# A change to a kernel

A Trainium2 kernel in raw Bass. Each change is traced through the code before it is run; then its result is given, and at the end why.

## The inputs

From the reference program:

~~~python
D_MODEL = 1024
BATCH = 1
SEQ = 256
DEPTH = 1
SSM_GROUP = 16
SSM_STATE = 64
SSM_WIDTH = D_MODEL // 2
SSM_GROUPS = SSM_WIDTH // SSM_GROUP
HEAD_DIM = 64
N_HEADS = D_MODEL // HEAD_DIM
N_KV = N_HEADS // 4
HPG = N_HEADS // N_KV
ATTN_WIDTH = N_HEADS * HEAD_DIM
KV_WIDTH = N_KV * HEAD_DIM
CMP_BLOCK = 32
CMP_STRIDE = 16
CMP_HIDDEN = 4 * HEAD_DIM
SLC_BLOCK = 64
SLC_TOPK = 16
WINDOW = 512
Q_CHUNK = 64
FORCED_SCORE = 1e4
IN_WIDTH = ATTN_WIDTH + 6 * KV_WIDTH + 3 * N_HEADS + SSM_WIDTH + 2 * D_MODEL
N_GROUPS = 4
EXP_PER_GROUP = 8
N_EXPERTS = N_GROUPS * EXP_PER_GROUP
TOPK_IN_GROUP = 2
D_EXPERT = D_MODEL // 4
MOE_BLOCK = 128
EPS = 1e-6
NEG = -1e30
GRID_W = 64
CTX_LEN = 256
NA_HEADS = 8
NA_WIN_R = 8
NA_WIN_C = 16
GQA_HEADS = 8
GQA_KV_HEADS = 2
Q_BLOCK = 128
ROPE_THETA = 10000.0
N_EXPERTS_2 = 32
TOP_K = 4
D_FF = D_MODEL
SWIGLU_LIMIT = 7.0
SWIGLU_ALPHA = 1.702
EXPERT_BLOCK = 128
NORM_EPS = 1e-6
NA_WIDTH = NA_HEADS * HEAD_DIM
IN_COLS = sum(IN_SPLITS)
def setup_inputs(seed=0):
    out = dict(first_inputs(seed))
    for name, value in second_inputs(seed + 1).items():
        if name != "x":
            out[name + "_2"] = value
    return out
def setup_inputs(seed=0):
    import zlib
    import numpy as np
    out = dict(_drawn_inputs(seed))
    spreads = {}
    factors = {'ada_b': 2.86,
     'norm1_g': 8.0,
     'ssm_lam_re': 8.0,
     'ssm_lam_im': 3.211,
     'ssm_log_dt': 3.302,
     'ssm_b_re': 4.525,
     'ssm_b_im': 6.224,
     'ssm_c_re': 5.281,
     'ssm_c_im': 4.282,
     'nsa_cmp_pos': 8.0,
     'norm2_g': 2.701,
     'moe_b_group': 8.0,
     'moe_b_expert': 7.041,
     'g_pre_mix_2': 2.766,
     'g_post_ffn_2': 4.008,
     'rpb_2': 4.691,
     'g_qnorm_2': 4.212,
     'g_knorm_2': 6.384,
     'b_router_2': 3.074,
     'b_gu_2': 8.0,
     'b_dn_2': 8.0}
    for name, (base, spread) in spreads.items():
        noise = np.random.default_rng([zlib.crc32(name.encode()), seed]).standard_normal(out[name].shape)
        drawn = base * np.exp(spread * noise) if base else spread * noise
        out[name] = __import__('jax').numpy.asarray(drawn.astype(out[name].dtype))
    for name, factor in factors.items():
        out[name] = (out[name] * factor).astype(out[name].dtype)
    return out
~~~

## The kernel

This version passes the check below. Parts that the changes do not touch are left out, as marked.

~~~python
from contextlib import ExitStack
import numpy as np
import concourse.bass as bass
from concourse import mybir
F32 = mybir.dt.float32
BF16 = mybir.dt.bfloat16
I32 = mybir.dt.int32
ALU = mybir.AluOpType
ACT = mybir.ActivationFunctionType
AX = mybir.AxisListType
P = 128
T = 256
D = 1024
KD = D // P
TT = T // P
HD = 64
NCMP = 15
EPS = 1e-6
NEG = -1e30
E = 32
# ... lines 21 to 30 left out
def constants():
    p = np.arange(P)
    parts = {}
    parts["ident"] = np.eye(P)
    parts["ones"] = np.ones((P, P))
# ... lines 36 to 60 left out
    at, cols = 0, []
    for name, a in parts.items():
        CONST[name] = (at, a.shape[1])
        at += a.shape[1]
        cols.append(a)
    return np.ascontiguousarray(np.concatenate(cols, 1).astype(np.float32))
# ... lines 67 to 74 left out
def tiles(I):
    dense = np.empty((len(DENSE), P, SLOT), np.float32)
    for i, (name, at, rows, n) in enumerate(DENSE):
# ... lines 78 to 83 left out
def packed(I):
# ... lines 85 to 97 left out
    for n, name in enumerate(("ssm_c_re", "ssm_c_im")):
        c = I[name].reshape(4, P, 64).transpose(1, 0, 2)
        ssm[:, 512 * n:512 * n + 512] = np.concatenate([c, c], 2).reshape(P, 512)
    for n, name in enumerate(("ssm_b_re", "ssm_b_im")):
# ... lines 102 to 110 left out
class Counts:
    def __init__(self, known):
        self.known, self.names, self.values, self.n = known, {}, {}, {}
    def mark(self, sem, key):
        name = self.names[id(sem)]
        assert (name, key) not in self.values, (name, key)
        self.n[name] = self.values[name, key] = self.n.get(name, 0) + 1
        return 1
    def nth(self, sem, key):
        return 1 if self.known is None else self.known[self.names[id(sem)], key]
def program(nc, A, const, ssm, tables, out, known):
    counts = Counts(known)
    mark, nth = counts.mark, counts.nth
    with ExitStack() as ctx:
        def sb(name, shape, dt=F32):
            return ctx.enter_context(nc.sbuf_tensor(name, shape, dt))
        def sem(name):
            return ctx.enter_context(nc.semaphore(name))
# ... lines 129 to 133 left out
        def cst(name, a=None, b=None):
            at, n = CONST[name]
            return K[:, at + (a or 0):at + (n if b is None else b)]
        packs = K[:, NCONST:NCONST + 3 * P].rearrange("p (a b) -> p a b", b=P)
        ring = sb("ring", [P, RING, SLOT])
        xT = sb("xT", [P, KD, T])
        hT = sb("hT", [P, KD, 2 * T])
        hN = sb("hN", [P, TT, D])
        cols = sb("cols", [P, 3, P])
# ... lines 143 to 155 left out
        rstd = sb("rstd", [P, 2 * T])
        rows = rstd[:, T:2 * T]
        ARENA = 16100
        arena = sb("arena", [P, ARENA])
        ps = ctx.enter_context(nc.psum_tensor("ps", [P, 8, 512], F32))
# ... lines 161 to 170 left out
        xtok = hflat[:, 0:TT * D].rearrange("p (t h c) -> p t h c", h=2, c=512)
        grow = hflat[:, 2048:3072].rearrange("p (h c) -> p h c", c=512)
        junk = hflat[:, 3072:4096].rearrange("p (h c) -> p h c", c=512)
        scaled = xT[:, :, :].rearrange("p a b -> p (a b)").rearrange("p (t h c) -> p t h c", h=2, c=512)
# ... lines 175 to 212 left out
        blocks = [[hT[:, 4 * kv + c // 4, T + (c % 4) * 64:T + (c % 4 + 1) * 64] for c in range(16)] for kv in range(2)]
        bd = carve(0, 2, 4 * P)
        cR = carve(1024, 2, 4 * P)
        bR = carve(2048, 2, 256)
        bbuf = carve(2560, 2, 256)
        LA = Lay(s_at)
        Eb = [LA(1024), LA(1024)]
        PT = [LA(1024), LA(1024)]
        sgl = LA(2, 2, T)
        mgd = hN[:, :, :].rearrange("p a b -> p (a b)").rearrange("p (k t) -> p k t", t=T)
        ctxN = hflat[:, 0:TT * D].rearrange("p (a b) -> p a b", b=D)
        yS = LA(4, T)
# ... lines 225 to 230 stand in the diff
        qbT = L2(4, T)
        kbT = L2(2, 2 * T)
        vN = L2(4, 512)
        vbN = L2(4, P)
        o2 = L2(KD, T)
        at2 = L2.at
        E2 = [L2(1024), L2(1024)]
        PT2 = [L2(1024), L2(1024)]
        nab2 = L2(8, T)
        L3 = Lay(at2)
        qbN = L3(TT, 512)
# ... lines 242 to 245 left out
        M = Lay()
# ... lines 247 to 273 left out
        crow = M(4, E)
# ... lines 275 to 278 left out
        def chunk(key, src, *shape):
            chunks.append((key, src, shape))
# ... lines 281 to 291 left out
        for i, (n, c, at) in enumerate(IN1):
# ... lines 293 to 330 left out
        for i, (key, _, _) in enumerate(chunks):
            index[key] = i if i < n1 else front2_at + i - n1
# ... lines 333 to 337 left out
        def weights(eng, key):
            i = index[key]
            eng.wait_ge(full[i % RING], 16 * (i // RING + 1))
            return slot_ap(i, chunks[i if i < n1 else i - front2_at + n1][2])
        def load(sp, key, i, src, shape):
# ... lines 343 to 352 left out
        filled = signal("psum_filled")
        emptied = signal("psum_emptied")
        vemptied = signal("psum_emptied_by_vector")
        madeV = signal("made_by_vector")
        madeA = signal("made_by_scalar")
# ... lines 358 to 377 left out
        block = ctx.enter_context(nc.Block())
        pending = [0]
        def mm(*a, start, stop, **k):
            ins = nc.tensor.matmul(*a, start=start, stop=stop, **k)
            if pending[0] and start and not stop:
                ins.then_inc(freed, pending[0])
                pending[0] = 0
            return ins
        @block.sync
        def _(sp):
            sp.dma_start(K[:, :], const[:, :]).then_inc(const_in, 16)
            for i in range(n1):
                key, src, shape = chunks[i]
                load(sp, key, i, src, shape)
                if key == ("u", 0):
# ... lines 393 to 407 left out
            for i in range(n1, len(chunks)):
                key, src, shape = chunks[i]
                at = index[key]
# ... lines 411 to 416 left out
            def load_moe2(e, wait):
                for j in range(12):
# ... lines 419 to 423 left out
                    else:
                        src = A["w_dn_2"][bass.ds(e, 1), (j - 8) * 256:(j - 7) * 256, :].rearrange("e (k p) c -> p (e k) c", p=P)
                        sp.dma_start(slot_ap(i, (2, D)), src).then_inc(full[i % RING], 16)
# ... lines 427 to 442 left out
        def _(g):
            g.wait_ge(madeA, nth(madeA, "cols"))
            for kv in range(2):
                g.wait_ge(emptied, nth(emptied, ("p1", 6 + kv)))
                for c in range(16):
# ... lines 448 to 450 left out
                    last = nc.gpsimd.tensor_scalar(b[:, 0:60].rearrange("p (g n) -> p g n", n=NCMP), src,
                                                   cols[:, 0, 72 + 16 * kv + c:73 + 16 * kv + c], None, ALU.add)
# ... lines 453 to 476 left out
        def _(pe):
            ident = cst("ident")
            ones = cst("ones")
            def occupy(bank, n, add=False):
                zeros = cst("before", 0, 1).bitcast(BF16)[:, 0:1].broadcast_to([P, 512])
                for _ in range(n):
                    nc.tensor.matmul(ps[:, bank, :], cst("ident", 0, 64).bitcast(BF16), zeros, start=not add, stop=not add,
                                     skip_group_check=True)
# ... lines 485 to 489 left out
            last.then_inc(filled, mark(filled, "cols"))
# ... lines 491 to 495 left out
            def sumsq(key, bank, sq, n=T):
                pe.wait_ge(madeA, nth(madeA, ("sq", key)))
                for k in range(KD):
                    last = mm(ps[:, bank, 0:n], ones, sq[:, k, :], start=k == 0, stop=k == KD - 1)
                last.then_inc(filled, mark(filled, ("ss", key)))
# ... lines 501 to 749 left out
            def router(n, c):
# ... lines 751 to 756 left out
                pe.wait_ge(madeA, nth(madeA, ("sq", n, c)))
# ... lines 758 to 811 left out
            for c in range(4):
                b = 2 * ((c + 1) % 2)
                if c >= 2:
                    pe.wait_ge(madeV, nth(madeV, ("mgd", c - 2)))
# ... lines 816 to 831 left out
            pe.wait_ge(madeV, nth(madeV, ("mgd", 2)))
            for c in range(4):
                w = weights(pe, ("wo", c))
                for m in range(2):
                    for k in range(KD):
                        if c == 0 and m == 0 and k == 6:
                            pe.wait_ge(madeV, nth(madeV, ("mgd", 3)))
# ... lines 839 to 845 left out
            def moe_front(n):
                router_turn(n)
                for j, bank in enumerate((0, 2, 3, 4)):
                    tt, q = j // 2, j % 2
                    for k in range(4):
                        last = transpose(ps[:, bank, k * P:(k + 1) * P], xT[:, 4 * q + k, tt * P:(tt + 1) * P])
                last.then_inc(filled, mark(filled, ("hN", n)))
                if n == 2:
                    for k in range(KD):
                        last = mm(ps[:, 5 + k // 4, (k % 4) * P:(k % 4 + 1) * P], gain[:, 0, k:k + 1].broadcast_to([P, P]), ident,
# ... lines 856 to 859 left out
                occupy(7, 13 if n == 1 else 3)
                pe.wait_ge(madeV, nth(madeV, ("chosen", n)))
                for tt in range(TT):
                    mm(ps[:, 1, 256 + tt * E:256 + (tt + 1) * E], cst("before"), Am[:, tt, :], start=True, stop=tt == 0)
                    if tt == 1:
                        mm(ps[:, 1, 256 + E:256 + 2 * E], ones, Am[:, 0, :], start=False, stop=True)
                for tt in range(TT):
                    last = mm(ps[0:1, 1, 384:384 + E], ones[:, 0:1], Am[:, tt, :], start=tt == 0, stop=tt == 1)
# ... lines 868 to 923 left out
            def down_group(it, u, s):
                w = [group_tile(it, u, 8 + x, (2, D)) for x in range(4)]
# ... lines 926 to 931 left out
            def rows2(e, j):
                i = moe2_at + j
                pe.wait_ge(full[i % RING], e * 16 + 16 * (i // RING + 1))
                return slot_ap(i, (2, D))
            def hidden2(e, u, s, xs):
                for n in range(2):
                    for r in range(2):
                        mm(ps[64 * r:64 * r + 64, 1 + n, :], esel16[u][0:96], bias16[0:96, n * D + r * 512:n * D + (r + 1) * 512],
# ... lines 940 to 961 left out
            def hidden_strips(e, u, s, xs):
                for n in range(2):
                    for x in range(4):
                        mm(ps[32 * x:32 * x + 32, 1 + n, 0:256], esel16[u][0:96, 0:MORE],
                           bias16[0:96, n * D + x * 256:n * D + (x + 1) * 256], start=True, stop=False)
# ... lines 967 to 983 left out
            def moe1():
                s, x = S[1, "first"], S[1, "more"]
                def further(it, u, p, q, b):
                    occupy(7, 6, True)
# ... lines 988 to 990 left out
                    occupy(7, 7, True)
# ... lines 992 to 995 left out
                    occupy(7, 4, True)
# ... lines 997 to 1027 left out
            def moe2():
                s, x = S[2, "first"], S[2, "more"]
                def further(it, u, e, q, b):
                    occupy(7, 9, True)
# ... lines 1032 to 1034 left out
                    occupy(7, 4, True)
                    pe.wait_ge(x["xs"], q + 1)
                    hidden_strips(e, u, x, xsM)
                    occupy(7, 7, True)
# ... lines 1039 to 1070 left out
                occupy(7, 10, True)
                pe.wait_ge(madeV, nth(madeV, ("tables", 2)))
                run_experts(pe, 2, further, first, begin)
                pe.wait_ge(s["ys"], E + 1)
                pe.wait_ge(s["spread"], E + 1)
                scatter(s, ysF, ohtF[1])
            moe_front(1)
            moe1()
            last = mm(ps[:, 0, 0:1], ones, csil[:, 0:1], start=True, stop=True)
            last.then_inc(filled, mark(filled, "moe1"))
            def context_turn(tt, bank):
                for k in range(KD):
                    last = transpose(ps[:, bank + k // 4, (k % 4) * P:(k % 4 + 1) * P], ctxN[:, tt, k * P:(k + 1) * P])
                last.then_inc(filled, mark(filled, ("ctx", tt)))
            pe.wait_ge(madeA, nth(madeA, "ctx rows"))
# ... lines 1086 to 1098 stand in the diff
                if g >= 4:
                    pe.wait_ge(emptied, nth(emptied, ("p2", g - 4)))
                turn2[0] += 1
                return g % 4, g
            def fill2(outs):
                b, g = bank2()
                if g == 1:
                    pe.wait_ge(madeA, nth(madeA, "hctx"))
                for o, lhs, rhs in outs:
                    for k in range(KD):
                        if g == 0 and k % 2 == 0:
                            pe.wait_ge(madeA, nth(madeA, ("h2", k // 2)))
                        last = mm(o(b), lhs(k), rhs(k), start=k == 0, stop=k == KD - 1)
                last.then_inc(filled, mark(filled, ("p2", g)))
            w = weights(pe, ("kvb2", 0))
# ... lines 1114 to 1117 left out
            for c in range(2):
                w = weights(pe, ("qb2", c))
# ... lines 1120 to 1122 left out
            for c in range(2):
                w = weights(pe, ("ka2", c))
# ... lines 1125 to 1127 left out
            for c in range(2):
                w = weights(pe, ("va2", c))
# ... lines 1130 to 1133 left out
            for c in range(2):
                w = weights(pe, ("qa2", c))
# ... lines 1136 to 1154 left out
            def post_squares(c):
                pe.wait_ge(madeA, nth(madeA, ("sq", "post", c)))
                for k in (2 * c, 2 * c + 1):
                    last = mm(ps[:, 0, 0:T], ones, hT[:, k, T:2 * T], start=k == 0, stop=k == KD - 1)
# ... lines 1159 to 1161 left out
            for c in range(4):
# ... lines 1163 to 1165 left out
                if c % 2 == 0:
                    oo = [weights(pe, ("oo" + x, c // 2)) for x in "ab"]
                for n in range(2):
                    for m in range(2):
                        mc = (c % 2) * 2 + m
                        for k in range(4):
                            last = mm(ps[:, b + n, m * T:(m + 1) * T], oo[n][:, k, mc * P:(mc + 1) * P], o2[:, 4 * n + k, :],
# ... lines 1173 to 1176 left out
            for c in range(4):
                w = weights(pe, ("w_o2", c))
                for m in range(2):
                    for k in range(KD):
                        if c == 0 and m == 0 and k == 6:
                            pe.wait_ge(madeV, nth(madeV, ("mgd2", 3)))
                        last = mm(ps[:, 4 + c, m * T:(m + 1) * T], w[:, k, m * P:(m + 1) * P], mgd[:, k, :],
# ... lines 1184 to 1189 left out
            occupy(6, 17)
# ... lines 1191 to 1195 left out
            last = mm(ps[:, 0, 0:1], ones, csil[:, 0:1], start=True, stop=True)
            last.then_inc(filled, mark(filled, "moe2"))
        @block.scalar
        def _(act_):
            a = nc.scalar.activation
            act_.dma_start(hN[:, :, :], A["x"].rearrange("(a p) d -> p a d", p=P)).then_inc(xin, 16)
            def copy(dst, src, scale=1.0):
                return a(dst, src, ACT.Copy, scale=scale)
            def sqrt(key, dst):
                act_.wait_ge(madeV, nth(madeV, ("var", key)))
                a(dst, dst, ACT.Sqrt).then_inc(madeA, mark(madeA, ("std", key)))
            def square(key, src):
                a(hT[:, :, T:2 * T], src, ACT.Square).then_inc(madeA, mark(madeA, ("sq", key)))
# ... lines 1209 to 1214 left out
            act_.wait_ge(filled, nth(filled, "cols"))
            copy(cols[:, :, :].rearrange("p a b -> p (a b)"), ps[:, 0, 0:3 * P])
            act_.drain()
            a(csil[:, :], cols[:, 0, 104:128], ACT.Sigmoid).then_inc(madeA, mark(madeA, "cols"))
            a(small[:, 0, :], cols[:, 2, 32:48], ACT.Exp).then_inc(madeA, mark(madeA, "dt"))
            act_.wait_ge(filled, nth(filled, "x"))
            for tt in range(TT):
                for q in range(2):
                    last = copy(xT[:, 4 * q:4 * q + 4, tt * P:(tt + 1) * P], ps[:, (1, 4)[tt] + q, :].rearrange("p (k t) -> p k t", t=P))
            act_.drain()
            square("n1", xT[:, :, :])
            act_.wait_ge(madeV, nth(madeV, "angle"))
            a(small[:, 4, :], small[:, 1, :], ACT.Exp)
            a(small[:, 5, :], small[:, 3, :], ACT.Sin, scale=SIN2PI)
            a(small[:, 6, :], small[:, 3, :], ACT.Sin, scale=SIN2PI / 2).then_inc(madeA, mark(madeA, "trig"))
            sqrt("n1", rstd[:, 0:T])
# ... lines 1231 to 1253 left out
            for k in range(5, KD):
                last = a(hT[:, k, 0:T], hT[:, k, 0:T], ACT.Identity, scale=gain[:, 0, k:k + 1], bias=mod1[:, k:k + 1])
# ... lines 1256 to 1272 left out
            def sines():
# ... lines 1274 to 1279 left out
                a(tabs[j % 2][:, 1, :], fr[j % 2], ACT.Sin, scale=SIN2PI)
                a(tabs[j % 2][:, 0, :], fr[j % 2], ACT.Sin, scale=SIN2PI / 2)
                act_.drain()
                a(tabs[j % 2][:, 0, :], tabs[j % 2][:, 0, :], ACT.Square).then_inc(madeA, mark(madeA, ("sin", j)))
                nsin[0] += 1
            two = lambda v: v.rearrange("p (a b) -> p a b", a=2)
            for i, (n, c, _) in enumerate(IN1):
# ... lines 1287 to 1339 left out
            def exp(n, i, u):
# ... lines 1341 to 1346 left out
                for s in range(ns):
                    bank, at = (2 * (i % 2) + s // 2, (s % 2) * nk) if n == 1 else (2 * (i % 2) + s, 0)
                    last = a(e_[:, s * nk:s * nk + m], ps[:, bank, at:at + m], ACT.Exp,
                             bias=stat[:, i % 2, s:s + 1], accum_out=stat[:, i % 2, 4 + s:5 + s])
# ... lines 1351 to 1361 left out
            def outs(n, i, u):
# ... lines 1363 to 1368 left out
                else:
# ... lines 1370 to 1374 left out
                    last = copy(o2[:, at:at + 4, tt * P:(tt + 1) * P], ps[:, 6, :].rearrange("p (h t) -> p h t", t=P))
                last.then_inc(emptied, mark(emptied, ("O", n, i)))
            gate_at = [0]
            def gate_products(n):
                for i in range(gate_at[0], gate_at[0] + n):
                    if i % (2 * KD) == 2 * KD - 1:
# ... lines 1381 to 1383 left out
                        dst = mgd[:, 2 * c:2 * c + 2, :] if x == 0 else hT[:, 2 * c:2 * c + 2, T:2 * T]
                        copy(dst, ps[:, 7, :].rearrange("p (m t) -> p m t", t=T)).then_inc(emptied, mark(emptied, ("gate", group)))
                gate_at[0] += n
            def attention(n, units):
# ... lines 1388 to 1390 left out
                for i, u in enumerate(units):
# ... lines 1392 to 1397 left out
            def sigmoids(key):
                act_.drain()
                a(mgd[:, :, :], mgd[:, :, :], ACT.Sigmoid)
                a(hT[:, :, T:2 * T], hT[:, :, T:2 * T], ACT.Sigmoid).then_inc(madeA, mark(madeA, key))
            def moe_front(n):
                for c in range(4):
                    act_.wait_ge(madeV, nth(madeV, ("xf", n, c)))
                    a(hT[:, 2 * c:2 * c + 2, T:2 * T], xT[:, 2 * c:2 * c + 2, :], ACT.Square).then_inc(madeA, mark(madeA, ("sq", n, c)))
                sqrt(n, stok[:, :])
                act_.wait_ge(madeV, nth(madeV, ("r", n)))
                act_.wait_ge(filled, nth(filled, ("hN", n)))
                for j, bank in enumerate((0, 2, 3, 4)):
                    tt, q = j // 2, j % 2
                    last = a(hN[:, tt, q * 512:(q + 1) * 512], ps[:, bank, :], ACT.Identity, scale=rtok[:, tt:tt + 1])
# ... lines 1412 to 1422 left out
            def moe(n):
                s, x = S[n, "first"], S[n, "more"]
                gs, sh = scales[n]
                def half_out(s, half, dst, bank):
                    for k in range(4):
                        d = 4 * half + k
                        last = a(dst[:, d, :], ps[:, bank, k * P:(k + 1) * P], ACT.Identity, scale=gs[:, d:d + 1], bias=sh[:, d:d + 1])
                    last.then_inc(s["xs"], 1)
                def block_of(s, q, onehotT, second=None):
# ... lines 1432 to 1439 left out
                    a(sg[:, 0:w], glu[:, 0:w], ACT.Sigmoid, scale=1.702 if n == 2 else 1.0).then_inc(s["sig"], 1)
# ... lines 1441 to 1463 left out
            last.then_inc(madeA, mark(madeA, "ysig"))
            sigmoids("gates")
            moe_front(1)
            moe(1)
            act_.wait_ge(ctx_in, 16)
            for tt in range(TT):
                a(hflat[:, (2 + tt) * D:(3 + tt) * D], ctxN[:, tt, :], ACT.Square, accum_out=rn[:, tt:tt + 1])
            act_.drain()
            a(rn[:, 4:6], rn[:, 0:2], ACT.Sqrt, scale=1.0 / D, bias=rn[:, 2:3]).then_inc(madeA, mark(madeA, "ctx std"))
            act_.wait_ge(madeV, nth(madeV, "ctx r"))
            for tt in range(TT):
                last = a(ctxN[:, tt, :], ctxN[:, tt, :], ACT.Identity, scale=rn[:, 4 + tt:5 + tt])
# ... lines 1476 to 1502 stand in the diff
                act_.wait_ge(filled, nth(filled, ("p2", g)))
                fn(ps[:, g % 4, :]).then_inc(emptied, mark(emptied, ("p2", g)))
                turn2[0] += 1
            for h in range(2):
                def kv_b(b):
                    copy(kbN[:, 2 * h:2 * h + 2, :], two(b)[:, :, 0:P])
                    return copy(vbN[:, 2 * h:2 * h + 2, :], two(b)[:, :, P:2 * P])
                take2(kv_b)
            for c in range(2):
                take2(lambda b: copy(qbN[:, :, c * 256:(c + 1) * 256], two(b)))
            sqrt("heads", rn[:, 0:24])
            for m in range(4):
# ... lines 1515 to 1530 left out
            for c in range(4):
                act_.wait_ge(filled, nth(filled, ("y2", c)))
                for m in range(2):
                    k = 2 * c + m
                    a(o2[:, k, :], ps[:, 4 + c, m * T:(m + 1) * T], ACT.Identity, scale=gain[:, 4, k:k + 1])
                a(hT[:, 2 * c:2 * c + 2, T:2 * T], two(ps[:, 4 + c, :]), ACT.Square).then_inc(madeA, mark(madeA, ("sq", "post", c)))
            sqrt("post", rstd[:, 0:T])
            moe_front(2)
            moe(2)
            a(rn[:, 22:24], rn[:, 6:8], ACT.Sqrt)
            act_.wait_ge(filled, nth(filled, "moe2"))
            for h in range(2):
                last = a(junk[:, h, :], ps[:, 4 + h, :], ACT.Square, accum_out=rn[:, h:h + 1])
# ... lines 1544 to 1546 left out
            for h in range(2):
                last = a(junk[:, h, :], ps[:, 6 + h, :], ACT.Square, accum_out=rn[:, 2 + h:3 + h])
            last.then_inc(madeA, mark(madeA, ("token squares", 1)))
            sqrt("postf", stok[:, :])
        @block.vector
        def _(v):
            V = nc.vector
            tt_, ts, stt = V.tensor_tensor, V.tensor_scalar, V.scalar_tensor_tensor
# ... lines 1555 to 1558 left out
            def rms(key, bank, dst, n=D):
                v.wait_ge(filled, nth(filled, ("ss", key)))
                ts(dst, ps[:, bank, 0:T], 1.0 / n, EPS, ALU.mult, ALU.add).then_inc(madeV, mark(madeV, ("var", key)))
                v.wait_ge(madeA, nth(madeA, ("std", key)))
                V.reciprocal(dst, dst)
                v.drain()
            def modulate(dst, src, r, gs, sh, key):
                for k in range(KD):
                    last = stt(dst[:, k, :], src[:, k, :], gs[:, k:k + 1], r, ALU.mult, ALU.mult)
                if sh is not None:
                    v.drain()
                    for k in range(KD):
                        last = ts(dst[:, k, :], dst[:, k, :], sh[:, k:k + 1], None, ALU.add)
                last.then_inc(madeV, mark(madeV, key))
            V.memset(cpad, 0.0)
            v.wait_ge(const_in, 16)
            V.tensor_copy(ident16, cst("ident"))
            V.tensor_copy(causal16, cst("causal"))
            V.tensor_copy(cmpmask16, cst("cmpmask"))
            v.wait_ge(madeA, nth(madeA, "cols"))
            tt_(csil[:, :], csil[:, :], cols[:, 0, 104:128], ALU.mult)
            v.drain()
            V.tensor_copy(cpad[:, :, 0:3], csil.rearrange("p (r k) -> p k r", k=KD)).then_inc(madeV, mark(madeV, "csil"))
            lr, li = cols[:, 2, 0:16], cols[:, 2, 16:32]
            sm = lambda i: small[:, i, :]
            v.wait_ge(madeA, nth(madeA, "dt"))
            def step(ins):
                v.drain()
            step(tt_(sm(1), lr, sm(0), ALU.mult))
            step(tt_(sm(2), li, sm(0), ALU.mult))
            step(ts(sm(2), sm(2), 1.0 / TWO_PI, None, ALU.mult))
            step(ts(sm(3), sm(2), MAGIC, None, ALU.add))
            step(ts(sm(3), sm(3), -MAGIC, None, ALU.add))
            tt_(sm(3), sm(2), sm(3), ALU.subtract).then_inc(madeV, mark(madeV, "angle"))
            rms("n1", 6, rstd[:, 0:T])
            tt_(hT[:, :, 0:T], xT[:, :, :], over(rstd[:, 0:T], KD), ALU.mult)
            v.wait_ge(filled, nth(filled, ("mod columns", 0)))
            by_strip = lambda x: x.rearrange("p (m b) -> p m b", b=4)
            tt_(by_strip(mod1[:, 0:16]), ps[:, 2, :].rearrange("p (b m c) -> p m b c", m=4, c=32)[:, :, :, 0],
                by_strip(cols[:, 0, 0:16]), ALU.add).then_inc(vemptied, mark(vemptied, ("mod columns", 0)))
            v.drain()
            stt(gain[:, 0, :], mod1[:, 8:16], 1.0, cols[:, 0, 48:56], ALU.add, ALU.mult).then_inc(madeV, mark(madeV, "gain1"))
            v.drain()
            for k in range(5):
                last = ts(hT[:, k, 0:T], hT[:, k, 0:T], gain[:, 0, k:k + 1], mod1[:, k:k + 1], ALU.mult, ALU.add)
# ... lines 1604 to 1606 left out
            step(ts(sm(7), sm(7), -2.0, 1.0, ALU.mult, ALU.add))
# ... lines 1608 to 1612 left out
            step(ts(sm(8), sm(8), -1.0, None, ALU.add))
            V.reciprocal(sm(10), sm(10))
# ... lines 1615 to 1633 left out
            for n in range(2):
                d_ = bd[:, n, :].rearrange("p (j s h) -> p j s h", s=2, h=16)
                for s in range(2):
                    ts(d_[:, :, s, :], b3(bbuf[:, n, :]), cst("half", s, s + 1), None, ALU.mult)
                c3 = cR[:, n, :].rearrange("p (t c) -> p t c", c=P)
                last = stt(c3, c3, 1.0 if n == 0 else -1.0, over(cst("parity"), 4), ALU.mult, ALU.mult)
            last.then_inc(madeV, mark(madeV, "bd"))
            def fraction(j):
# ... lines 1642 to 1644 left out
                step(ts(f, cst("time", 0, T), th, MAGIC, ALU.mult, ALU.add))
                step(ts(f, f, -MAGIC, None, ALU.add))
                stt(f, cst("time", 0, T), th, f, ALU.mult, ALU.subtract).then_inc(madeV, mark(madeV, ("fr", j)))
            fraction(0)
            fraction(1)
            for j in range(16):
                tb = tabs[j % 2]
                v.wait_ge(madeA, nth(madeA, ("sin", j)))
                step(ts(tb[:, 0, :], tb[:, 0, :], -2.0, 1.0, ALU.mult, ALU.add))
# ... lines 1654 to 1673 left out
            for k in range(4):
                last = stt(yT[:, k, :], uT[:, k, :], cols[:, 2, 48 + k:49 + k], ps[:, 6 + k // 2, (k % 2) * T:(k % 2 + 1) * T],
# ... lines 1676 to 1685 left out
            def maxima(n, i, u):
# ... lines 1687 to 1690 left out
                dst = stat[:, i % 2, 0:ns].rearrange("p (a s) -> p a s", a=2)
                V.tensor_reduce(dst, sc[:, :, :, 0:m], AX.X, ALU.max, negate=True).then_inc(madeV, mark(madeV, ("mx", n, i)))
            def normalise(n, i, u):
                v.wait_ge(madeA, nth(madeA, ("exp", n, i)))
                ns, nk = seg(n, u)
                st = stat[:, i % 2, :]
                c = st[:, 8:8 + ns]
                step(V.reciprocal(c, st[:, 4:4 + ns]))
                if n == 1:
# ... lines 1700 to 1703 left out
                    if x == "cmp":
                        step(ts(c, c, cst("cmprow", tt, tt + 1), None, ALU.mult))
# ... lines 1706 to 1708 left out
            def bias(tt):
                v.wait_ge(bias_in[tt], 256)
                x = nab2[:, :, :].rearrange("p h (r c) -> p (h r) c", c=64)
                tt_(x, x, over(cst("namask"), 32), ALU.add).then_inc(madeV, mark(madeV, ("bias", tt)))
            def attention(n, units):
# ... lines 1714 to 1718 left out
                for i, u in enumerate(units):
# ... lines 1720 to 1726 left out
            tt_(mod1[:, 16:48], mod1[:, 16:48], cols[:, 0, 16:48], ALU.add)
            step(tt_(mod2[:, :, :], mod2[:, :, :], B(cols[:, 1, 0:48], 2), ALU.add))
# ... lines 1729 to 1746 left out
            def merge(key, gkey, out_key):
                v.wait_ge(madeA, nth(madeA, gkey))
                for c in range(4):
                    v.wait_ge(filled, nth(filled, (key, c)))
                    b = 2 * ((c + 1) % 2)
                    for n, x in ((0, mgd[:, 2 * c:2 * c + 2, :]), (1, hT[:, 2 * c:2 * c + 2, T:2 * T])):
                        tt_(x, ps[:, b + n, :].rearrange("p (m t) -> p m t", t=T), x, ALU.mult)
                    v.drain()
                    x = mgd[:, 2 * c:2 * c + 2, :]
# ... lines 1756 to 1758 left out
            stt(gain[:, 1, :], mod1[:, 32:40], 1.0, cols[:, 0, 56:64], ALU.add, ALU.mult)
            stt(gain[:, 2, :], mod2[:, 8:16, 0], 1.0, cols[:, 1, 48:56], ALU.add, ALU.mult)
            stt(gain[:, 3, :], mod2[:, 8:16, 1], 1.0, cols[:, 1, 48:56], ALU.add, ALU.mult)
            tt_(gain[:, 4, :], mod2[:, 16:24, 0], cols[:, 1, 56:64], ALU.mult)
            stt(gain[:, 5, :], mod2[:, 32:40, 0], 1.0, cols[:, 1, 64:72], ALU.add, ALU.mult)
            tt_(gain[:, 0, :], mod2[:, 40:48, 0], cols[:, 1, 72:80], ALU.mult)
            v.drain()
            tt_(wr1, wr1, B(gain[:, 1, :], 36), ALU.mult)
            tt_(gain[:, 2, :], gain[:, 2, :], cols[:, 0, 64:72], ALU.mult)
            V.memset(rn[:, 2:3], EPS)
            merge("branch", "gates", "mgd")
            clear_tables(1)
            for c in range(4):
                v.wait_ge(filled, nth(filled, ("tm", c)))
                for m in range(2):
                    k = 2 * c + m
                    last = stt(xT[:, k, :], ps[:, 4 + c, m * T:(m + 1) * T], mod1[:, 16 + k:17 + k], xT[:, k, :], ALU.mult, ALU.add)
# ... lines 1776 to 1778 left out
            def top_groups():
# ... lines 1780 to 1786 left out
                step(tt_(flat(t2), flat(t2), over(cst("earlier"), TT), ALU.mult))
                step(tt_(x, x, y, ALU.add))
                step(V.tensor_reduce(gx[:, :, 4:8], x, AX.X, ALU.add))
                step(ts(gx[:, :, 4:8], gx[:, :, 4:8], 0.5, NEG, ALU.is_ge, ALU.mult))
# ... lines 1791 to 1793 left out
            def top_experts(kth):
# ... lines 1795 to 1802 left out
                step(V.tensor_tensor_scan(cum, cst("restart"), t2[:, 0:TT * E], 0.0, ALU.mult, ALU.add))
                step(tt_(cum.rearrange("p (t e) -> p t e", e=E), cum.rearrange("p (t e) -> p t e", e=E), each(rt[:, :, 12], E), ALU.add))
                step(stt(t2[:, 0:TT * E], cum, kth + 0.5, t2[:, 0:TT * E], ALU.is_lt, ALU.mult))
                tt_(Am[:, :, :], gt, eq, ALU.add).then_inc(madeV, mark(madeV, ("chosen", 1 if kth == 2 else 2)))
            def moe_front(n):
# ... lines 1808 to 1811 left out
                ts(stok[:, :], ps[:, 1, 96:96 + P + 1:P], 1.0 / D, EPS, ALU.mult, ALU.add).then_inc(madeV, mark(madeV, ("var", n)))
                v.wait_ge(madeA, nth(madeA, ("std", n)))
                V.reciprocal(rtok[:, :], stok[:, :]).then_inc(madeV, mark(madeV, ("r", n)))
                v.drain()
                for tt in range(TT):
                    last = stt((lg if n == 1 else le)[:, tt, 0:nr], ps[:, 1, tt * P:tt * P + nr], rtok[:, tt:tt + 1],
# ... lines 1818 to 1829 left out
                step(stt(sel[:, :, 0:E], places, 1.0, Am[:, :, :], ALU.add, ALU.mult))
            def block_tables(n):
                N = E if n == 2 else E // 4
                cnt = ps[0:1, 1, 384:384 + E]
                c0, c1 = crow[0:1, 0, 0:N], crow[0:1, 1, 0:N]
# ... lines 1835 to 1837 left out
                step(ts(c0, cnt, 1.0 / MORE, (-SLOTS[n] - 0.5) / MORE + 0.5, ALU.mult, ALU.add))
                step(ts(c0, c0, MAGIC, None, ALU.add))
                step(ts(c0, c0, -MAGIC, 0.0, ALU.add, ALU.max))
                step(V.tensor_tensor_scan(c1, cst("ones", 0, N)[0:1], c0, 0.0, ALU.mult, ALU.add))
# ... lines 1842 to 1844 left out
            def shares(n):
# ... lines 1846 to 1852 left out
                step(V.reciprocal(rt[:, :, 10], rt[:, :, 10]))
                step(tt_(Wt[:, :, 0:E], Wt[:, :, 0:E], each(rt[:, :, 10], E), ALU.mult))
            scales = {1: (gain[:, 1, :], mod1[:, 24:32]), 2: (gain[:, 5, :], mod2[:, 24:32, 0])}
            def moe(n):
# ... lines 1857 to 1861 left out
                def gather_onehot(s, dst, g, slots, pair=1):
                    if n == 1:
                        last = tt_(dst.rearrange("p a (x s) -> p a x s", s=SLOTS[1]), of_slots(slots), of_group(sel, g), ALU.is_equal)
                    else:
                        for x in range(pair):
                            for tt in range(TT):
                                m = slots.shape[1]
                                last = ts(dst[:, tt, x * m:(x + 1) * m], slots, sel[:, tt, bass.ds(g + x, 1)], None, ALU.is_equal)
                    last.then_inc(s["gather_onehot"], 1)
                def spread_onehot(s, dst, g, slots):
# ... lines 1872 to 1875 left out
                    else:
                        for tt in range(TT):
                            m = slots.shape[1]
                            for x in range(P // m):
                                e = bass.ds(g, 1)
                                last = ts(dst[:, tt, x * m:(x + 1) * m], slots, sel[:, tt, e], Wt[:, tt, e],
# ... lines 1882 to 1888 left out
                def pair_out(s, dst, half=0, bank=0):
                    for k in range(4):
                        d = 4 * half + k
                        last = ts(dst[:, d, :], ps[:, bank, k * P:(k + 1) * P], gs[:, d:d + 1], sh[:, d:d + 1], ALU.mult, ALU.add)
# ... lines 1893 to 1899 left out
                def select(dst, e):
                    V.tensor_copy(dst[0:96], cst("third")[0:96, bass.ds(e, 1)].broadcast_to([96, SLOTS[2]])).then_inc(selected, 1)
                def units(s, q):
# ... lines 1903 to 1908 left out
                    else:
                        ts(glu[:, 0:w], ps[:, 1, 0:w], 7.0, None, ALU.min).then_inc(s["glu"], 1)
                        ts(lin[:, 0:w], ps[:, 2, 0:w], 7.0, -7.0, ALU.min, ALU.max)
                        v.drain()
                        stt(lin[:, 0:w], lin[:, 0:w], 1.0, glu[:, 0:w], ALU.add, ALU.mult)
# ... lines 1914 to 1916 left out
                slots0 = cst("time", 1, SLOTS[n] + 1)
                def further(it, u, e, q, b):
                    slots = cst("time", 1)[:, bass.ds(b * MORE + (SLOTS[n] - MORE), MORE)]
# ... lines 1920 to 1943 left out
                V.memset(crow[:, 3, 0:1], 0.0).then_inc(s["spread"], 1)
                block_tables(n)
                if n == 2:
                    select(esel16[0], 0)
                    v.wait_ge(s["gathered"], 2)
                    pair_out(s, xsP, 1, 3)
                shares(n)
                spread_onehot(s, ohsF, 0, slots0)
                if n == 1:
                    v.wait_ge(s["gathered"], 1)
                    pair_out(s, xsP, 0, 0)
                gather_onehot(s, ohgF, n, slots0, n)
                run_experts(v, n, further, first)
            moe_front(1)
# ... lines 1958 to 1963 stand in the diff
                    last = stt(xT[:, k, :], ps[:, 4 + k // 2, (k % 2) * T:(k % 2 + 1) * T], mod1[:, 40 + k:41 + k], xT[:, k, :], ALU.mult, ALU.add)
# ... lines 1965 to 1982 stand in the diff
            q3 = lambda x: x.rearrange("p t (h d) -> p (t h) d", d=HD)
            tt_(q3(qt1), q3(qbN), q3(qbN), ALU.mult)
            step(tt_(q3(kt1), q3(kbN), q3(kbN), ALU.mult))
            V.tensor_reduce(rn[:, 0:16], q3(qt1), AX.X, ALU.add)
            step(V.tensor_reduce(rn[:, 16:24], q3(kt1), AX.X, ALU.add))
            ts(rn[:, 0:24], rn[:, 0:24], 1.0 / HD, EPS, ALU.mult, ALU.add).then_inc(madeV, mark(madeV, ("var", "heads")))
            bias(0)
            v.wait_ge(madeA, nth(madeA, ("std", "heads")))
            step(V.reciprocal(rn[:, 0:24], rn[:, 0:24]))
            tt_(q3(qbN), q3(qbN), B(rn[:, 0:16], HD), ALU.mult)
            step(tt_(q3(kbN), q3(kbN), B(rn[:, 16:24], HD), ALU.mult))
            tt_(q3(qbN), q3(qbN), over(gqk[:, 0, :], 16), ALU.mult)
            step(tt_(q3(kbN), q3(kbN), over(gqk[:, 1, :], 8), ALU.mult))
            for x, x1, x2, nh in ((qbN, qt1, qt2, 8), (kbN, kt1, qt2, 2)):
                for tt in range(TT):
                    h3 = lambda y: y[:, tt, 0:nh * HD].rearrange("p (h d) -> p h d", d=HD)
                    h5 = lambda y: y[:, tt, 0:nh * HD].rearrange("p (h a b c) -> p h a b c", a=2, b=2, c=16)
                    tt_(h3(x1), h3(x), over(cst("ropecos", tt * HD, (tt + 1) * HD), nh), ALU.mult)
                    sn = cst("ropesin", tt * HD, (tt + 1) * HD).rearrange("p (a b c) -> p a b c", a=2, b=2)
                    for b in range(2):
                        tt_(h5(x2)[:, :, :, b, :], h5(x)[:, :, :, 1 - b, :],
                            sn[:, None, :, b, :].broadcast_to([P, nh, 2, 16]), ALU.mult)
                    v.drain()
                    step(tt_(h3(x), h3(x1), h3(x2), ALU.add))
# ... lines 2007 to 2019 left out
            rms("post", 0, rstd[:, 0:T])
            for c in range(4):
                y, x = o2[:, 2 * c:2 * c + 2, :], xT[:, 2 * c:2 * c + 2, :]
                step(tt_(y, y, over(rstd[:, 0:T], 2), ALU.mult))
# ... lines 2024 to 2035 left out
            sums = rn[:, 0:4].rearrange("p (t h) -> p t h", h=2)
            step(tt_(stok[:, :], sums[:, :, 0], sums[:, :, 1], ALU.add))
            ts(stok[:, :], stok[:, :], 1.0 / D, EPS, ALU.mult, ALU.add).then_inc(madeV, mark(madeV, ("var", "postf")))
            v.wait_ge(madeA, nth(madeA, ("std", "postf")))
            step(V.reciprocal(rtok[:, :], stok[:, :]))
            for tt in range(TT):
                for h in range(2):
                    stt(scaled[:, tt, h, :], scaled[:, tt, h, :], rtok[:, tt:tt + 1], xtok[:, tt, h, :], ALU.mult,
# ... lines 2044 to 2053 left out
def kernel(**inputs):
# ... lines 2055 to 2066 left out
    for _ in range(2):
# ... lines 2068 to 2071 left out
        out = nc.dram_tensor("out_0_dram", (T, D), F32, kind="ExternalOutput").ap()
        known = program(nc, A, const, ssm, tab, out, known)
    r = _run(nc, [arrays], core_ids=[0])
    return r.results[0]["out_0_dram"].reshape(1, T, D)
~~~

## The check

Each version is built for the chip and then run in the instruction-level simulator with its race detector on. The run must end, and the outputs must be finite and agree with the reference within bounds. A version can fail by a data race, a semaphore race, a deadlock, NaN or inf, wrong values, a read of memory that it has not written, or a refusal by the build. The simulator fills memory that was never written with NaN and refuses most reads of bytes that still belong to an earlier tile. The race detector takes semaphore waits and drains, with what follows from them, as order. Queue order serves between TensorE's matmuls and transposes, except in the row-tile case below; on another engine it does not order a compute instruction's write after an earlier compute instruction's read, whatever the distance. It also counts as data races, when nothing orders them, two engines on one PSUM bank and 32-partition quadrant, reads included; two matmuls from different row tiles of one tiling mode into one bank and quadrant; and two Pool instructions in which different Q7 cores both read or both write the same 16 partitions, the cores being counted from each operand's start partition. A wait on an engine's compute instruction covers its earlier compute instructions. Most reads of SBUF or PSUM bytes last written under another tensor's name are refused, padding included.

## Change 1, to the kernel above

~~~diff
--- before.py
+++ after.py
@@ -225,6 +225,7 @@
         oT = LA(KD, T)
         stat = sb("stat", [P, 2, 16])
         rn = sb("rn", [P, 24])
+        sum_weights = stat[:, :, :].rearrange("p a b -> p (a b)")[:, 0:2 * KD].rearrange("p (k n) -> p k n", n=2)
         L2 = Lay()
         kaT = L2(4, 2 * T)
         qaT = L2(4, T)
@@ -1086,13 +1087,21 @@
             context_turn(0, 2)
             for c in range(4):
                 pe.wait_ge(madeA, nth(madeA, ("sq", "fin", c)))
+                if c == 0:
+                    pe.wait_ge(madeV, nth(madeV, "sum weights"))
                 for k in (2 * c, 2 * c + 1):
-                    for n, sq in enumerate((mgd, o2)):
-                        last = mm(ps[:, n, 0:T], ones, sq[:, k, :], start=k == 0, stop=k == KD - 1)
+                    for tt in range(TT):
+                        last = mm(ps[:, tt, 0:2], mgd[:, k, tt * P:(tt + 1) * P], sum_weights[:, k, :], start=k == 0, stop=k == KD - 1)
                 if c == 1:
                     context_turn(1, 4)
             last.then_inc(filled, mark(filled, ("ss", "fin")))
-            occupy(7, 24)
+            occupy(7, 7)
+            for n, key in enumerate(("r12", "r1")):
+                pe.wait_ge(madeV, nth(madeV, ("diagonal", n)))
+                for tt in range(TT):
+                    j = 2 * n + tt
+                    last = mm(ps[:, 6 + n, tt * P:(tt + 1) * P], ones, rstd[:, j * P:(j + 1) * P], start=True, stop=True)
+                last.then_inc(filled, mark(filled, key))
             turn2 = [0]
             def bank2():
                 g = turn2[0]
@@ -1476,27 +1485,24 @@
             last.then_inc(madeA, mark(madeA, "ctx rows"))
             for c in range(4):
                 act_.wait_ge(madeV, nth(madeV, ("moe1 out", c)))
-                a(mgd[:, 2 * c:2 * c + 2, :], xT[:, 2 * c:2 * c + 2, :], ACT.Square)
-                for k in (2 * c, 2 * c + 1):
-                    last = a(o2[:, k, :], xT[:, k, :], ACT.Square, scale=cols[:, 0, 64 + k:65 + k])
-                last.then_inc(madeA, mark(madeA, ("sq", "fin", c)))
+                a(mgd[:, 2 * c:2 * c + 2, :], xT[:, 2 * c:2 * c + 2, :], ACT.Square).then_inc(madeA, mark(madeA, ("sq", "fin", c)))
             def context_out(tt, bank, ks):
                 for k in ks:
                     last = a(hT[:, k, T + tt * P:T + (tt + 1) * P], ps[:, bank + k // 4, (k % 4) * P:(k % 4 + 1) * P], ACT.Identity,
                              scale=gain[:, 3, k:k + 1], bias=mod2[:, k, 1:2])
                 return last
             act_.wait_ge(filled, nth(filled, ("ctx", 0)))
-            context_out(0, 2, (0, 1, 4, 5, 6, 7))
-            sqrt("fin", rstd[:, 0:T])
+            context_out(0, 2, (0, 1, 4, 5))
+            sqrt("fin", rn[:, 8:12])
+            context_out(0, 2, (6, 7))
             act_.wait_ge(filled, nth(filled, ("ctx", 1)))
             context_out(0, 2, (2, 3))
-            context_out(1, 4, range(KD)).then_inc(madeA, mark(madeA, "hctx"))
             for c in range(4):
                 act_.wait_ge(madeV, nth(madeV, ("h2 scaled", c)))
                 for k in (2 * c, 2 * c + 1):
                     last = a(hT[:, k, 0:T], hT[:, k, 0:T], ACT.Identity, bias=mod2[:, k, 0:1])
                 last.then_inc(madeA, mark(madeA, ("h2", c)))
-            sqrt("x2", rstd[:, T:2 * T])
+            context_out(1, 4, range(KD)).then_inc(madeA, mark(madeA, "hctx"))
             turn2 = [0]
             def take2(fn):
                 g = turn2[0]
@@ -1958,6 +1964,8 @@
             moe(1)
             v.wait_ge(madeA, nth(madeA, "ctx std"))
             V.reciprocal(rn[:, 4:6], rn[:, 4:6]).then_inc(madeV, mark(madeV, "ctx r"))
+            V.memset(sum_weights[:, :, 0], 1.0)
+            tt_(sum_weights[:, :, 1], cols[:, 0, 64:72], cols[:, 0, 64:72], ALU.mult).then_inc(madeV, mark(madeV, "sum weights"))
             v.wait_ge(filled, nth(filled, "moe1"))
             for c in range(4):
                 for k in (2 * c, 2 * c + 1):
@@ -1965,18 +1973,24 @@
                 last.then_inc(madeV, mark(madeV, ("moe1 out", c)))
             V.memset(crow[:, 3, 2:3], 0.0).then_inc(madeV, mark(madeV, ("shift", 2)))
             v.wait_ge(filled, nth(filled, ("ss", "fin")))
-            r12, r1 = rstd[:, 0:T], rstd[:, T:2 * T]
-            step(ts(r12, ps[:, 0, 0:T], EPS / D, EPS * EPS, ALU.mult, ALU.add))
-            stt(r12, ps[:, 1, 0:T], 1.0 / D, r12, ALU.mult, ALU.add).then_inc(madeV, mark(madeV, ("var", "fin")))
-            ts(r1, ps[:, 0, 0:T], 1.0 / D, EPS, ALU.mult, ALU.add).then_inc(madeV, mark(madeV, ("var", "x2")))
+            var12, var1 = rn[:, 8:10], rn[:, 10:12]
+            step(ts(var12, ps[:, 0:2, 0], EPS / D, EPS * EPS, ALU.mult, ALU.add))
+            ts(var1, ps[:, 0:2, 0], 1.0 / D, EPS, ALU.mult, ALU.add)
+            step(stt(var12, ps[:, 0:2, 1], 1.0 / D, var12, ALU.mult, ALU.add))
+            V.memset(crow[:, 3, 3:4], 0.0).then_inc(madeV, mark(madeV, ("var", "fin")))
             v.wait_ge(madeA, nth(madeA, ("std", "fin")))
-            step(V.reciprocal(r12, r12))
+            step(V.reciprocal(rn[:, 8:12], rn[:, 8:12]))
+            for n in range(2):
+                for j in (2 * n, 2 * n + 1):
+                    last = ts(rstd[:, j * P:(j + 1) * P], cst("ident"), rn[:, 8 + j:9 + j], None, ALU.mult)
+                last.then_inc(madeV, mark(madeV, ("diagonal", n)))
+            v.wait_ge(filled, nth(filled, "r12"))
+            r12, r1 = ps[:, 6, 0:T], ps[:, 7, 0:T]
             for c in range(4):
                 for k in (2 * c, 2 * c + 1):
                     last = stt(hT[:, k, 0:T], xT[:, k, :], gain[:, 2, k:k + 1], r12, ALU.mult, ALU.mult)
                 last.then_inc(madeV, mark(madeV, ("h2 scaled", c)))
-            v.wait_ge(madeA, nth(madeA, ("std", "x2")))
-            step(V.reciprocal(r1, r1))
+            v.wait_ge(filled, nth(filled, "r1"))
             for k in range(KD):
                 stt(xT[:, k, :], xT[:, k, :], cols[:, 0, 64 + k:65 + k], r1, ALU.mult, ALU.mult)
             v.wait_ge(emptied, nth(emptied, ("p2", 3)))
~~~

### Trace

1. Hunks, in order.
- Names: `sum_weights`, a view of `stat` columns 0..15 as [P,8,2].
- PE: the sums turn token-major, `ps[:, tt, 0:2]` in banks 0 and 1. There is a new wait on "sum weights", `occupy(7, 24)` becomes 7, and new matmuls from `rstd` go to banks 6 (r12) and 7 (r1), with two new marks on `filled`.
- ACT: the weighted squares into `o2` go. `sqrt("fin")` now covers `rn[:, 8:12]`, `context_out(1, ...)` with "hctx" moves behind the "h2" loop, and `sqrt("x2")` goes.
- Vector, first part: writes `sum_weights`.
- Vector, second part: variances in `rn[:, 8:12]`, a memset of `crow[:, 3, 3:4]`, diagonals into `rstd`, and r12 and r1 read from PSUM. The wait on ("std", "x2") and `step(V.reciprocal(r1, r1))` go.

2. `sum_weights`: flat index 2k+n, k 0..7, reaches 15, inside the 32 columns of `stat`. Column 0 is 1.0 and column 1 is g² from `cols[:, 0, 64:72]`. The mark sits on the `tt_` after the memset, and a wait on it covers the memset. The name stays `stat`, and its printed attention-1 users end before moe(1). PE waits for the mark at c=0 ahead of its first read, so every byte is written first.

3. Sums: `lhsT` = `mgd[:, k, tt*128:...]` is [128,128] and `rhs` is [128,2], so the output is [token, 2]. k=0 starts and k=7 stops. The groups for tt=0 and tt=1 sit in banks 0 and 1, so neither start clears the other's bits. `context_turn(1, 4)` after c=1 writes banks 4 and 5, whose `moe1 out` reads (k=0..3) ended before ("sq", "fin", 1). Values: column 0 is Σx² and column 1 is Σx²g², the same as the old square with scale g.

4. Variances: `step(ts(var12...))` drains before `stt` reads `var12`. `var1` is written between them, and the second `step` drains both. The memset then carries the mark ("var", "fin"). ACT takes the root of columns 8..11 and Vector waits for ("std", "fin"). `rn` columns 8..11 miss 0:2, 2:3 and 4:6, which are the printed live ones.
The new `crow` byte comes after the "shift" 2 mark. Whether a DMA waits on that mark and covers the byte depends on left-out lines, so nothing is concluded from it.

5. Diagonals: j=0,1 hold r12 for tt=0,1 and j=2,3 hold r1. `step(reciprocal)` drains before they are read as scalars. PE computes `ones`ᵀ @ diag, which puts r[t] in every partition at column t. j = 2n+tt matches the writer. Off-diagonal products are 0 times a finite number. r12 lands in `ps[:, 6, 0:256]` and r1 in `ps[:, 7, 0:256]`.

6. Banks 6 and 7: does PE meet a Vector read there? The `moe1 out` reads at c=2 and 3 end before ("sq", "fin", 3), which PE waits for ahead of `occupy(7, 7)`. While Vector reads bank 6, PE writes bank 7; Vector touches bank 7 only after the "r1" wait. The fills use g % 4, banks 0..3. ACT's takes from g=4 follow `sqrt("heads")`, which follows Vector's r1 reads. Each new `stt` has one PSUM tensor input, which the Trainium skill's PSUM page allows (two from PSUM would be wrong).

7. Moved "hctx": fill g=0 waits only for ("h2", 0..3) and g=1 waits for "hctx". Are tiles 0 and 1 the own tokens? The rope loop runs `for tt in range(TT)` on `kbN`, so h=0 is `hT[:, :, 0:T]`, and the context half is first needed at g=1. Banks 2 and 3 are written by g=2 and 3, after "hctx". `context_out` for k=2,3 still waits for ("ctx", 1), because those bytes overlay `ctxN` row tile 1. Vector's writes of `hT[:, k, 0:T]` follow "r12", which covers both context turns. No cycle: ctx 0, ctx 1, ss fin, var, std, diagonals, r12, h2 and hctx form a chain.

8. Removed block: what did `v.wait_ge(madeA, ("std","x2"))` and `step(V.reciprocal(r1, r1))` order? `step` is a `v.drain()`. It stood between two loops:
- reads: `stt(hT[:, k, 0:T], xT[:, k, :], gain[:, 2, k:k + 1], r12, ...)`, k=0..7;
- writes: `stt(xT[:, k, :], xT[:, k, :], cols[...], r1, ...)`, k=0..7.
Both are Vector, and the second overwrites exactly the bytes the first reads. Now only `v.wait_ge(filled, nth(filled, "r1"))` stands between them.

9. Does that wait carry the order? PE's "r1" matmuls follow `pe.wait_ge(madeV, ("diagonal", 1))`. Vector raises that mark in the diagonal loop, before `v.wait_ge(filled, "r12")` and so before the first read of the "h2 scaled" loop. Everything PE has seen at "r1" is therefore older than the eight reads. The marks ("h2 scaled", c) go to ACT, and PE sees ACT's ("h2", 0) only in fill g=0, after "r1" has been raised. No path returns from the reads to Vector.

10. Trips: k=0 reads `xT[:, 0, :]` and the later k=0 write hits it with seven other `stt` between. k=4 is the same at the same distance, and k=7 the same. The check states that queue order on an engine other than TensorE does not order a write after an earlier read, whatever the distance. The first `v.drain()` or wait that could cover the reads, `v.wait_ge(emptied, ("p2", 3))`, comes after the writes. The Trainium skill's VectorE page likewise says that the per-op DRAIN is not a data-visibility fence. The suspicion stands.

11. Remaining same-engine pairs: the heads' rewrite of `rn[:, 0:24]` comes after the "r12" wait, which covers the diagonal reads. The later `rstd` write in `rms("post")` is far behind PE's reads and waits on a later `filled`.

12. Weighing: arithmetic, bank use, legality and semaphore order close as far as printed lines show. The lost drain leaves the `xT` write unordered after the `xT` reads on Vector on every schedule. The forecast is a data race on `xT` between the "h2 scaled" `stt` and the r1 `stt`; the `crow` byte is only a possible, unseen matter behind it.

Verdict before the run: it fails with a data race (chance of passing: 5 in 100).

### Result

The version passed the check. It also gave the right result on a Trainium2 chip.

## Why change 1 passed

A near version failed with a data race:

~~~text
RaceCondition: Single-core race (core 0)
WRITE(hT) without proper synchronization with prior op READ(hT) which is PE instruction #2457, but this WRITE is only synchronized with PE instructions through #2446.
Prior Instruction I-2905 :  PE Matmult out=[dt.float32@ps_set+2304:[[4096, 128], [1, 128]]] in=[dt.float32@consts_set:[[1876, 128], [1, 128]], dt.float32@hT_set+1280:[[4096, 128], [1, 128]]] start_tensor_calc=True stop_tensor_calc=True is_transpose=True tile_size=(128, 128) tile_position=(0, 0) 
[cut]
~~~

From that version to this one:

~~~diff
--- before.py
+++ after.py
@@ -1493,7 +1493,9 @@
                 return last
             act_.wait_ge(filled, nth(filled, ("ctx", 0)))
-            context_out(0, 2, range(4))
+            context_out(0, 2, (0, 1, 4, 5))
             sqrt("fin", rn[:, 8:12])
-            context_out(0, 2, range(4, KD))
+            context_out(0, 2, (6, 7))
+            act_.wait_ge(filled, nth(filled, ("ctx", 1)))
+            context_out(0, 2, (2, 3))
             for c in range(4):
                 act_.wait_ge(madeV, nth(madeV, ("h2 scaled", c)))
@@ -1501,5 +1503,4 @@
                     last = a(hT[:, k, 0:T], hT[:, k, 0:T], ACT.Identity, bias=mod2[:, k, 0:1])
                 last.then_inc(madeA, mark(madeA, ("h2", c)))
-            act_.wait_ge(filled, nth(filled, ("ctx", 1)))
             context_out(1, 4, range(KD)).then_inc(madeA, mark(madeA, "hctx"))
             turn2 = [0]
~~~

The tightest place is the context output. `ctxN` row tile 1 occupies elements 1024 to 2047 of `hflat`, and `hT[:, k, T:T + P]` starts at 512k+256. For k=2 and 3 that is 1280 and 1792, inside row tile 1. For k=0 and 1 it is 256 and 768, in row tile 0, and k from 4 up lies beyond 2047. So only k=2 and 3 must follow `context_turn(1, 4)`, and `act_.wait_ge(filled, nth(filled, ("ctx", 1)))` stands before `context_out(0, 2, (2, 3))`.

The near version ran `context_out(0, 2, range(4))` with only ("ctx", 0) awaited. Its message names a transpose reading `hT_set+1280` into `ps_set+2304`, which is bank 4, k=2 of the second turn. The unordered write is likely the k=2 output. The rule is in the message and the code: the write must be synchronised with PE's read.

The `xT` pair blamed in the trace has no printed drain between its two loops, and the one printed wait there, on "r1", covers Vector only through the second diagonal mark, which is older than the reads. The detector did not report it. A possible reason, not run separately, is that each later `stt` itself reads the bytes it overwrites. The stated checker rule alone would have predicted a report, so this acceptance is not explained by a printed line. The chip result was right; the Trainium skill describes the Vector queue as strict FIFO.

The trace in hindsight. Steps 8 and 9 are true as written: the drain is gone, and the "r1" wait does not cover the reads. The conclusions of steps 10 and 12 went wrong. Step 10 concluded "The suspicion stands" from the queue-order rule and assumed without a check that it also catches a write whose own instruction reads the same bytes: `stt(xT[:, k, :], xT[:, k, :], cols[:, 0, 64 + k:65 + k], r1, ...)`. The printed line shows that in-place form, which should have lowered the certainty. Step 10 also leaned on the VectorE page's DRAIN warning, which concerns a read after a write, while this pair is a write after a read.

Step 11 is partly false: the "r12" wait covers only the reads of `rn` for j=0 and 1. Those for j=2 and 3 are covered by `v.wait_ge(filled, nth(filled, "r1"))`, since PE waits for ("diagonal", 1) before it. Step 7 did close the near version's danger correctly.

To carry over. When outputs are reordered over a buffer that overlays a transpose's source, compute each output's offset and put the wait for the reading turn before every output that lands in its source. Do not use the read-after-write DRAIN warning as evidence about an in-place write after an earlier read on the same engine.
